# A change to a kernel

A Trainium2 kernel in raw Bass. Each change is traced through the code before it is run; then its result is given, and at the end why.

## The inputs

From the reference program:

~~~python
D_MODEL = 1024
BATCH = 1
SEQ = 1024
DEPTH = 1
DEC_BATCH = 8
DEC_SEQ = 1
PAST_LEN = 8192
PAGE_SIZE = 128
D_MIX = D_MODEL
N_HEADS_A = 8
HEAD_DIM_A = 64
N_KV_A = 2
N_HEADS_IDX = 8
HEAD_DIM_IDX = 64
TOPK_MAX = 256
Q_BLOCK = 128
N_HEADS_R = 8
DK_R = 64
DV_R = (D_MIX - N_HEADS_A * HEAD_DIM_A) // N_HEADS_R
HGRN_CHUNK = 64
D_FF = 2816
LN_EPS = 1e-5
RMS_EPS = 1e-6
DN_ALPHA = (2 * DEPTH) ** 0.25
DN_BETA = (8 * DEPTH) ** -0.25
A_Q = N_HEADS_A * HEAD_DIM_A
A_KV = N_KV_A * HEAD_DIM_A
I_Q = N_HEADS_IDX * HEAD_DIM_IDX
I_K = HEAD_DIM_IDX
I_W = N_HEADS_IDX
R_QF = N_HEADS_R * DK_R
R_V = N_HEADS_R * DV_R
SPLIT_SIZES = (A_Q, A_KV, A_KV, I_Q, I_K, I_W, R_QF, R_QF, R_V, R_V)
SPLIT_POINTS = tuple(int(s) for s in np.cumsum(SPLIT_SIZES)[:-1])
D_IN = int(sum(SPLIT_SIZES))
kernel_name = "hymba_dsa_hgrn2_macaron_deepnorm_step"
F32 = jnp.float32
~~~

The reference program's inputs, by name, type and shape:

~~~text
x_prompt: float32 [1, 1024, 1024]
x_sample: float32 [8, 1, 1024]
cache_k: float32 [1, 640, 128, 2, 64]
cache_v: float32 [1, 640, 128, 2, 64]
cache_kidx: float32 [1, 640, 128, 64]
state_hgrn: float32 [1, 8, 8, 64, 64]
page_table: int32 [8, 64]
w_in: float32 [1, 1024, 3400]
w_out: float32 [1, 1024, 1024]
hgrn_lb: float32 [2, 512]
hgrn_norm_g: float32 [1, 512]
ffn1_wg: float32 [1, 1024, 2816]
ffn1_wu: float32 [1, 1024, 2816]
ffn1_wd: float32 [1, 2816, 1024]
ffn2_wg: float32 [1, 1024, 2816]
ffn2_wu: float32 [1, 1024, 2816]
ffn2_wd: float32 [1, 2816, 1024]
ln1_g: float32 [1, 1024]
ln1_b: float32 [1, 1024]
ln2_g: float32 [1, 1024]
ln2_b: float32 [1, 1024]
ln3_g: float32 [1, 1024]
ln3_b: float32 [1, 1024]
~~~

## The kernel

This version passes the check below. Parts that the changes do not touch are left out, as marked.

~~~python
import math
from contextlib import ExitStack
import numpy as np
import concourse.bass as bass
from concourse import mybir
def build_decoder_step(nc, I, O):
    f32, u32, i32 = mybir.dt.float32, mybir.dt.uint32, mybir.dt.int32
    ALU, ACT, AX = mybir.AluOpType, mybir.ActivationFunctionType, mybir.AxisListType
    P = 128
    D = 1024
    DT = D // P
    SEQ, NB = 1024, 8
    TOK = SEQ + NB
    TG = 3
    TW = TOK // TG
    BLK = SEQ // P
    FF = 2816
    FT = FF // P
    SLAB = 256
    NSLAB = FF // SLAB
    H, HD, GRP = 8, 64, 2
    TOPK = 256
    PAGE, NPAGES, NPHYS = 128, 64, 640
    FIRST_TOPK = TOPK // P
    QB0, KB0, QI0, KI0, RQ0, RF0, RI0, RG0 = 0, 512, 768, 1280, 1352, 1864, 2376, 2888
    ALPHA = 2.0 ** 0.25
    LN_EPS, RMS_EPS = 1e-5, 1e-6
    NEG = -3.0e38
    MASKED = 1.0e30
    KSCALE = HD ** -0.5
    ctx = ExitStack()
    with ctx:
        def sb(name, shape, dt=f32):
            return ctx.enter_context(nc.sbuf_tensor(name, shape, dt))
        def sem(name):
            return ctx.enter_context(nc.semaphore(name))
        def dram(name, shape):
            return nc.dram_tensor(name, shape, f32, kind="Internal").ap()
        ACTS = sb("acts", [P, DT, TOK])
        BIG = sb("big", [P, FT * TOK])
        RING = sb("weight_ring", [P, 4, DT * SLAB])
        WD = sb("down_weights", [P, 2, FT * P])
        TMP = sb("tmp", [P, 4 * TOK])
        AUX = sb("aux", [P, 2048])
        PS = ctx.enter_context(nc.psum_tensor("ps", [P, 8, 512], f32))
        IDENT = sb("ident", [P, P])
        MEAN1 = sb("mean_ones", [P, P])
        HALF1 = sb("half_ones", [P, P])
        TRI = sb("tri", [P, P])
        ROW63 = sb("row63", [P, 2, NB])
        CAUSAL = sb("causal", [P, 2 * P])
        LEVELS = sb("level_masks", [P, 7, P], mybir.dt.uint8)
        PARAMS = sb("params", [P, 6, DT])
        LB = sb("lower_bound", [P, 4, 4])
        BITS = sb("bits", [P, 33], u32)
        IOTA = sb("iota_slots", [P, TOPK])
        SLOT = sb("slot", [P, 2])
        CAND = sb("candidate", [P, 10], u32)
        FOUND = sb("found", [P, 10], u32)
        REJ = sb("rejected", [P, 10], u32)
        CNT = sb("counts", [P, 10])
        SMALL = sb("small", [P, 240])
        PGI = sb("page_ids", [P, 4], i32)
        PGX = sb("page_rows", [P, 8, 4], u32)
        GIDX = sb("gather_rows", [P, 16], u32)
        HT = BIG[:, :].rearrange("p (f t) -> p f t", t=TOK)
        XIN = BIG[:, 0:9 * D].rearrange("p (b d) -> p b d", d=D)
        C4 = 4 * TOK
        QIT = BIG[:, 0:C4].rearrange("p (f t) -> p f t", t=TOK)
        QT = BIG[:, C4:2 * C4].rearrange("p (f t) -> p f t", t=TOK)
        RI = BIG[:, 2 * C4:2 * C4 + 4096].rearrange("p (b c) -> p b c", c=512)
        OTA, OTR = QIT, BIG[:, 2 * C4:3 * C4].rearrange("p (f t) -> p f t", t=TOK)
        RG = BIG[:, 3 * C4:3 * C4 + 9 * 512].rearrange("p (b c) -> p b c", c=512)
        o_k3 = 3 * C4 + 9 * 512
        K3 = BIG[:, o_k3:o_k3 + 3 * TOK].rearrange("p (g t) -> p g t", t=TOK)
        o_kv = o_k3 + 3 * TOK
        KV = BIG[:, o_kv:o_kv + 9 * 256].rearrange("p (b c) -> p b c", c=256)
        assert o_kv + 9 * 256 <= FT * TOK
        SQ = BIG[:, 3 * C4:3 * C4 + 2 * DT * TW].rearrange("p (u d t) -> p u d t", u=2, d=DT)
        SG = TMP[:, 0:TOK].rearrange("p (g t) -> p g t", t=TW)
        SUM = TMP[:, TOK:2 * TOK].rearrange("p (g t) -> p g t", t=TW)
        VAR = TMP[:, 2 * TOK:3 * TOK].rearrange("p (g t) -> p g t", t=TW)
        RSTD = TMP[:, 3 * TOK:4 * TOK].rearrange("p (g t) -> p g t", t=TW)
        XOUT = BIG[:, 0:2 * D].rearrange("p (u d) -> p u d", d=D)
# ... lines 85 to 107 left out
        MIX = [[(w_in, QI0, 256)], [(w_in, QI0 + 256, 256)], [(w_in, KB0, 256)], [(w_in, KI0, 72)],
# ... lines 109 to 120 left out
        EPS = SMALL[:, 232:236]
        MIXER = True
        KX = QT_ = BIG[:, C4:C4 + 4096].rearrange("p (u c) -> p u c", c=1024)
        KD = BIG[:, 2 * C4 + 2304:2 * C4 + 3072].rearrange("p (u c) -> p u c", c=384)
        KXT = BIG[:, 2 * C4:2 * C4 + 2048].rearrange("p (u c) -> p u c", c=1024)
        DPROD = BIG[:, 2 * C4 + 2048:2 * C4 + 2304].rearrange("p (u c) -> p u c", c=P)
        RELU = BIG[:, 3 * C4:3 * C4 + 2048].rearrange("p (u c) -> p u c", c=1024)
        QITOK = BIG[0:NB, 3 * C4 + 2048:3 * C4 + 2560].rearrange("p (h d) -> p h d", d=HD)
        QIPROD = BIG[0:NB, 3 * C4 + 2560:3 * C4 + 3072].rearrange("p (h d) -> p h d", d=HD)
        SCORE_AT = {b: P * sum(range(FIRST_TOPK + 1, b + 1)) for b in range(FIRST_TOPK, BLK)}
        WDF = WD[:, :, :].rearrange("p s c -> p (s c)")
        def score(b):
            return WDF[:, SCORE_AT[b]:SCORE_AT[b] + P * (b + 1)]
        o_wd = P * sum(range(FIRST_TOPK + 1, BLK + 1))
        RIS = WDF[0:NB, o_wd:o_wd + 512]
        SDEC = WDF[:, o_wd + 512:o_wd + 512 + 516].rearrange("p (g k) -> p g k", k=PAGE + 1)
        SDECF = WDF[:, o_wd + 512:o_wd + 512 + 516]
        HD3 = WDF[:, o_wd + 1028:o_wd + 1124].rearrange("p (w t b) -> p w t b", w=3, t=4)
        QB = WDF[:, o_wd + 1124:o_wd + 1252].rearrange("p (r h b) -> p r h b", r=2, h=H)
        assert o_wd + 1252 <= 2 * FT * P
        KIW = AUX[:, 0:9 * 72].rearrange("p (b c) -> p b c", c=72)
        WIS = AUX[:, 648:648 + 72].rearrange("p (b h) -> p b h", h=H)
        JUNK = BIG[:, o_kv + 2304:o_kv + 2560].bitcast(mybir.dt.uint8)
        DCMP = K3[:, 2, 9 * HD:9 * HD + 258].bitcast(mybir.dt.bfloat16).rearrange("p (g k) -> p g k", k=PAGE + 1)
        DEQ, DRK = TMP[:, 1540:2056], TMP[:, 2056:2572]
        DGT = TMP[:, 1024:1540]
        RESET = TMP[:, 2572:3088]
        o_hot = 2 * TOK
        DONE_HOT = BIG[:, o_hot:o_hot + 1024].rearrange("p (g r) -> p g r", r=TOPK)
        DRANK = BIG[:, o_hot + 1024:o_hot + 1540].rearrange("p (g k) -> p g k", k=PAGE + 1)
        DJUNK = BIG[:, o_hot + 1540:o_hot + 1540 + P]
        EQ, PRE, GT = TMP[:, 1024:2048], TMP[:, 2048:3072], TMP[:, 3072:4096]
        HQ, HF, HK = (BIG[:, TOK * i:TOK * (i + 1)] for i in range(3))
        PF, SF = BIG[:, 3 * TOK:3 * TOK + SEQ], TMP[:, 0:1024]
        LV = TMP[:, 1024:3072].rearrange("p (u t) -> p u t", t=SEQ)
        KTOK = TMP[:, 3072:4096].rearrange("p (c x) -> p c x", x=P)
        AT = AUX[:, :].rearrange("p (u c t) -> p u c t", u=2, c=BLK)
        SC = K3[:, 2, 0:9 * HD].rearrange("p (c e) -> p c e", e=HD)
        OSQ = LV[:, 0, :]
        SM = TMP[:, 0:2048].rearrange("p (u c) -> p u c", c=1024)
        PT = TMP[:, 2048:4096].rearrange("p (u c) -> p u c", c=1024)
        OTOK = AUX[:, 0:1024].rearrange("p (u c) -> p u c", c=512)
        KS = BIG[:, 2 * C4:2 * C4 + 2048].rearrange("p (j c) -> p j c", c=P)
        VS = BIG[:, 2 * C4 + 2048:2 * C4 + 4096].rearrange("p (j c) -> p j c", c=P)
        KTD = TMP[:, 0:2056].rearrange("p (b c) -> p b c", c=TOPK + 1)
        SDD = TMP[0:H, 2056:4112].rearrange("p (b c) -> p b c", c=TOPK + 1)
        PTD = AUX[:, 0:P].rearrange("p (j h) -> p j h", h=H)
        PTN = AUX[0:1, P:P + 64].rearrange("p (b h) -> p b h", h=H)
        QD = AUX[:, 192:256].rearrange("p (h b) -> p h b", b=NB)
        OD = AUX[0:H, 1024:2048].rearrange("p (b c) -> p b c", c=P)
        VN = K3[0:1, 2, 0:1024].rearrange("p (b c) -> p b c", c=P)
        S0 = BIG[:, C4:C4 + 2048].rearrange("p (t b e) -> p t b e", t=4, b=NB)
        VB = BIG[:, C4 + 2048:C4 + 4096].rearrange("p (t b e) -> p t b e", t=4, b=NB)
# ... lines 174 to 178 left out
        NORMG = sb("norm_g", [P, 512])
        WDEC = SMALL[:, 0:32].rearrange("p (g h) -> p g h", h=H)
        DCNT, GTC, PCC = SMALL[:, 32:36], SMALL[:, 36:40], SMALL[:, 40:48]
        NEED, EXCL, INCL = SMALL[:, 48:52], SMALL[:, 52:56], SMALL[:, 56:60]
        KEY, PG = SMALL[:, 64:80], SMALL[:, 80:96]
        NMX, MX = SMALL[:, 96:98], SMALL[:, 98:100]
        SUMS = SMALL[:, 104:120].rearrange("p (u h) -> p u h", h=H)
        RSUM = SMALL[:, 120:128]
        SS, SR = SMALL[:, 128:144], SMALL[:, 144:160]
        CGP, NEEDP = SMALL[:, 160:166], SMALL[:, 166:172]
        DL, SN = SMALL[0:NB, 172:180], SMALL[0:NB, 180:181]
        NF, DMX, DSUM = SMALL[0:H, 184:192], SMALL[0:H, 192:200], SMALL[0:H, 200:208]
        NFW = SMALL[0:H, 208:216]
        DSS = SMALL[0:NB, 216:224]
# ... lines 193 to 217 left out
        at_qk, at_sm, at_exp, at_tr, at_ptc, at_pv, at_on, at_ott, at_otc = (sem("at_" + x) for x in (
            "logits", "max", "exp", "turned", "pt", "pv", "normed", "out_turned", "out_copied"))
# ... lines 220 to 226 left out
        UNITS = [("f", "qi", 0 + j // 2, j % 2, tg, j) for j in range(4) for tg in range(TG)]
# ... lines 228 to 231 left out
        NRI = len(UNITS)
# ... lines 233 to 236 left out
        NBITS = 32
        EARLY = 4
        LOOPED = NBITS - 3 * EARLY
        def steps():
            return [(b, h) for b in range(BLK - 1, -1, -1) for h in range(H)]
        STEPS = steps()
        NPASS = 8
        def halves(x, h):
            v = x.rearrange("p (n s h) -> p n s h", s=2, h=h)
            return v[:, :, 0, :], v[:, :, 1, :]
# ... lines 247 to 275 left out
        def pool_mixer(pool, G, link):
            kidx_rows = I["cache_kidx"][0].rearrange("n (s k) d -> (n s) (k d)", k=16)
            def gather_keys(r):
                gp, sub = divmod(r, 8)
                if r >= 4:
                    pool.wait_ge(kx_turned, r - 3)
                pool.indirect_dma_start(KX[:, r % 4, :], None, kidx_rows,
                                        bass.IndirectOffsetOnAxis(ap=PGX[:, sub, gp:gp + 1], axis=0),
                                        bounds_check=NPHYS * 8 - 1, oob_is_err=False).then_inc(kx_in[r % 4], 16)
# ... lines 285 to 290 left out
            with nc_ok:
# ... lines 292 to 328 left out
                pool.wait_ge(unit_out, NRI)
                pool.dma_start(q_s.rearrange("(t p) b -> p t b", p=P), QT[:, :, SEQ:TOK]).then_inc(q_out, 16)
                pool.dma_start(ri_s, RIS).then_inc(ri_out, 16)
                pool.wait_ge(unit_out, N2)
# ... lines 333 to 382 left out
        def pe_mixer(pe, cols, norm_stats):
            T, M = nc.tensor.transpose, nc.tensor.matmul
            loaded = [0]
            def unit(u):
                kind, name, m, a, x, _ = UNITS[u]
                n = MIX0 + m
                if u == 0 or UNITS[u - 1][2] != m:
                    pe.wait_ge(ring_in[n % 4], reach[n])
                if u >= 3:
                    pe.wait_ge(unit_out, u - 2)
                for k in range(DT):
                    if kind == "f":
                        w = RING[:, n % 4, :].rearrange("p (k c) -> p k c", c=SLAB)
                        last = M(PS[:, u % 3, 0:TW], w[:, k, P * a:P * a + P], ACTS[:, k, cols(x)],
                                 start=k == 0, stop=k == DT - 1)
                    else:
                        rows = P if x < BLK else NB
                        w = RING[:, n % 4, 0:DT * a].rearrange("p (k c) -> p k c", c=a)
                        last = M(PS[0:rows, u % 3, 0:a], ACTS[:, k, P * x:P * x + rows], w[:, k, :],
# ... lines 402 to 405 left out
            for b in range(9):
                rows = P if b < BLK else NB
                if b >= 2:
                    pe.wait_ge(k3_ready, b - 1)
# ... lines 410 to 416 left out
            def turn_keys(r):
                pe.wait_ge(kx_in[r % 4], 16 * (r // 4 + 1))
                if r >= 2:
                    pe.wait_ge(kxt_a, r - 1)
                    pe.wait_ge(kxt_d, r - 1)
                for j in range(8):
                    last = T(PS[:, 2 * (r % 2) + j // 4, P * (j % 4):P * (j % 4) + P], KX[:, r % 4, P * j:P * j + P], IDENT[:, :])
                last.then_inc(kx_turned, 1)
            def key_logits(r):
                gp = r // 8
                pe.wait_ge(kxt_a, r + 1)
                pe.wait_ge(kxt_d, r + 1)
                if r >= 2:
                    pe.wait_ge(dix_read, 2 * r - 2)
                for j in range(8):
                    last = M(PS[:, 6 + r % 2, 32 * j:32 * j + 32], KXT[:, r % 2, P * j:P * j + P],
                             QB[:, :, :, 2 * gp:2 * gp + 2], start=True, stop=True)
                last.then_inc(dix_done, 1)
            pe.wait_ge(k3_ready, 9)
# ... lines 436 to 444 left out
            for i in range(6 * H):
                b, h = divmod(i, H)
                b += FIRST_TOPK
                if i >= 2:
                    pe.wait_ge(ix_relu, i - 1)
                rows = slice(64 * (h % 2), 64 * (h % 2) + 64)
                n = P * (b + 1)
                for c in range(0, n, 512):
                    last = M(PS[:, 4 + 2 * (i % 2) + c // 512, 0:min(512, n - c)], QIT[rows, h // 2, P * b:P * b + P],
                             K3[rows, 2, c:min(c + 512, n)], start=True, stop=True)
                last.then_inc(ix_done, 1)
            pe.wait_ge(ix_relu, 6 * H)
            def count(i):
                pe.wait_ge(dcmp_done, i + 1)
                M(PS[:, 3, 0:4], HALF1[:, :], DCNT, start=True, stop=True).then_inc(dcnt_done, 1)
            for i in range(N2 - N1):
                unit(N1 + i)
                if i % 2 == 0 and i // 2 < LOOPED:
                    count(i // 2)
            for u in range(N2, N2 + 6):
                unit(u)
            def select():
                pe.wait_ge(fin_a, 1)
                M(PS[:, 5, 0:4], HALF1[:, :], GTC, start=True, stop=True)
                M(PS[:, 5, 8:12], TRI[:, :], DRK.rearrange("p (g k) -> p g k", k=PAGE + 1)[:, :, PAGE], start=True, stop=True)\
                    .then_inc(fin_a_mm, 1)
                for u in range(N2 + 18, N2 + 21):
                    unit(u)
                pe.wait_ge(fin_b, 1)
                M(PS[:, 6, 0:4], TRI[:, :], DRK.rearrange("p (g k) -> p g k", k=PAGE + 1)[:, :, PAGE], start=True, stop=True)
                for half in range(2):
                    last = M(PS[0:H, 7, 4 * half:4 * half + 4], ROW63[:, half, :],
                             DGT.rearrange("p (g k) -> p g k", k=PAGE + 1)[:, :, PAGE], start=True, stop=True)
                last.then_inc(fin_b_mm, 1)
                for u in range(N2 + 21, N2 + 24):
                    unit(u)
                for gp in range(4):
                    pe.wait_ge(fin_c, gp + 1)
                    if gp >= 2:
                        pe.wait_ge(fin_c_read, gp - 1)
                    for sh in range(2):
                        for half in range(2):
                            rows = slice(64 * half, 64 * half + 64)
                            last = M(PS[:, 4 + 2 * (gp % 2) + half, 129 * sh:129 * sh + 129],
                                     DONE_HOT[rows, gp, P * sh:P * sh + P], DRANK[rows, gp, :], start=True, stop=True)
                    last.then_inc(fin_c_mm, 1)
                pe.wait_ge(fin_c_read, 4)
            for t in range(4):
# ... lines 493 to 498 left out
                for lv in range(NPASS):
                    if lv == 0:
                        pe.wait_ge(h_prep, t + 1)
                        if t:
                            pe.wait_ge(h_orow, t)
                    else:
                        pe.wait_ge(h_lev, 7 * t + lv)
                    for hd in range(2):
                        n = 2 * (NPASS * t + lv) + hd
                        if n >= 2:
                            pe.wait_ge(h_at, n - 1)
                        rows = slice(64 * hd, 64 * hd + 64)
                        for c in range(BLK):
                            k = (HK if lv == 0 else LV[:, lv % 2])[rows, P * c:P * c + P]
                            q = (HQ if lv == 0 else LV[:, lv % 2])[rows, P * c:P * c + P]
                            last = M(PS[:, 4 + 2 * hd + c // 4, P * (c % 4):P * (c % 4) + P], k, q, start=True, stop=True)
                        last.then_inc(h_mm, 1)
                pe.wait_ge(h_kt, t + 1)
                pe.wait_ge(h_at, 2 * NPASS * (t + 1))
                for c in range(BLK):
                    last = T(PS[:, 4 + c // 4, P * (c % 4):P * (c % 4) + P], LV[:, 0, P * c:P * c + P], IDENT[:, :])
                last.then_inc(h_kt_mm, 1)
                pe.wait_ge(h_ktok, t + 1)
                for c in range(BLK):
                    last = M(PS[:, 6 + c // 4, P * (c % 4):P * (c % 4) + P], KTOK[:, c, :], RI[:, c, P * t:P * t + P],
                             start=True, stop=True)
                last.then_inc(h_u, 1)
                for c in range(BLK):
                    if c:
                        pe.wait_ge(h_state, BLK * t + c)
                    for hd in range(2):
                        rows = slice(64 * hd, 64 * hd + 64)
                        out = PS[:, 4 + hd, HD * c:HD * c + HD]
                        e0 = P * t + HD * hd
                        last = M(out, AT[:, hd, c, :], RI[:, c, e0:e0 + HD], start=True, stop=c == 0)
                        if c:
                            last = M(out, LV[rows, 1, P * c:P * c + P], SC[rows, c, :], start=False, stop=True)
                last.then_inc(h_o, 1)
                if t == 2:
                    select()
            pe.wait_ge(h_orow, 4)
            def qk(i):
                b, h = STEPS[i]
                if i >= 2:
                    pe.wait_ge(at_sm, i - 1)
                rows = slice(64 * (h % 2), 64 * (h % 2) + 64)
                n = P * (b + 1)
                for c in range(0, n, 512):
                    last = M(PS[:, 4 + 2 * (i % 2) + c // 512, 0:min(512, n - c)], QT[rows, h // 2, P * b:P * b + P],
                             K3[rows, h // 4, c:min(c + 512, n)], start=True, stop=True)
                last.then_inc(at_qk, 1)
            def turn_probs(i):
                b, _ = STEPS[i]
                pe.wait_ge(at_exp, i + 1)
                if i:
                    pe.wait_ge(at_ptc, i)
                for j in range(b + 1):
                    last = T(PS[:, j // 4, P * (j % 4):P * (j % 4) + P], SM[:, i % 2, P * j:P * j + P], IDENT[:, :])
                last.then_inc(at_tr, 1)
            def pv(i):
                b, h = STEPS[i]
                pe.wait_ge(at_ptc, i + 1)
                if h == 0 and i:
                    pe.wait_ge(at_on, i // H)
                for j in range(b + 1):
                    c = P + HD * (h // 4)
                    last = M(PS[:, 2, HD * h:HD * h + HD], PT[:, i % 2, P * j:P * j + P], KV[:, j, c:c + HD],
                             start=j == 0, stop=j == b)
                last.then_inc(at_pv, 1)
            def turn_out_rows(bi):
                pe.wait_ge(at_on, bi + 1)
                if bi:
                    pe.wait_ge(at_otc, bi)
                for j in range(4):
                    last = T(PS[:, 3, P * j:P * j + P], OTOK[:, bi % 2, P * j:P * j + P], IDENT[:, :])
                last.then_inc(at_ott, 1)
            qk(0)
            for i in range(64):
                if i + 1 < 64:
                    qk(i + 1)
                turn_probs(i)
                if i:
                    pv(i - 1)
                if i >= H and i % H == 2:
                    turn_out_rows(i // H - 1)
            pv(63)
            turn_out_rows(7)
            pe.wait_ge(ks_in, 16 * 32)
            pe.wait_ge(at_sm, 64)
            for a in range(4):
                for j in range(4):
                    last = T(PS[:, 4 + a, P * j:P * j + P], KS[:, 4 * a + j, :], IDENT[:, :])
                last.then_inc(d_kt, 1)
            pe.wait_ge(ds_prod, 1)
            pe.wait_ge(at_otc, BLK)
            for t in range(4):
                last = M(PS[0:2, t, :], HALF1[:, 0:P:64], T2[:, t], start=True, stop=True)
            last.then_inc(ds_mm, 1)
            pe.wait_ge(d_ktc, 6)
            pe.wait_ge(qd_in, 32)
            pe.wait_ge(or2_ready, 1)
            for b in range(NB):
                last = M(PS[0:H, b, 0:TOPK + 1], QD[:, :, b], KTD[:, b, :], start=True, stop=True)
            last.then_inc(d_qk, 1)
            pe.wait_ge(d_p, 1)
# ... lines 604 to 611 left out
            for b in range(NB):
                out = PS[0:H, 6 + b // 4, P * (b % 4):P * (b % 4) + P]
                for half in range(2):
                    M(out, PTD[:, 2 * b + half, :], VS[:, 2 * b + half, :], start=half == 0, stop=False)
                last = M(out, PTN[:, b, :], VN[:, b, :], start=False, stop=True)
            last.then_inc(d_pv, 1)
            for b in range(BLK):
# ... lines 619 to 630 left out
            for d in range(DT):
# ... lines 632 to 635 left out
                for tg in range(TG):
                    if d >= 2:
                        pe.wait_ge(z_done, 24 + 3 * d + tg + 1 - 6)
                    elif d == 1 and tg == 0:
                        pe.wait_ge(d_od, 1)
                    for k in range(DT):
                        src = OTA[:, k, cols(tg)] if k < 4 else OTR[:, k - 4, cols(tg)]
                        last = M(PS[:, 3 * (d % 2) + tg, 0:TW], w[:, k, P * (d % 2):P * (d % 2) + P], src,
                                 start=k == 0, stop=k == DT - 1)
                    last.then_inc(y_done, 1)
            norm_stats(1)
        def act_mixer(act, A, link):
            act.wait_ge(lb_diff, 1)
            A(LB[:, 2, :], LB[:, 2, :], ACT.Sigmoid).then_inc(lb_sig, 1)
            def unit(u):
                kind, name, m, a, x, j = UNITS[u]
                act.wait_ge(unit_done, u + 1)
                rows = P if kind == "f" or x < BLK else NB
                width = TW if kind == "f" else a
                src = PS[0:rows, u % 3, 0:width]
                cols = slice(TW * x, TW * x + TW)
                func, scale = ACT.Copy, 1.0
                if name == "qi":
# ... lines 659 to 663 left out
                elif name == "q":
                    dst, scale = QT[:, j, cols], KSCALE
                elif name == "ri":
                    dst = RI[:, x, 256 * j:256 * j + 256] if x < BLK else RIS[:, 256 * j:256 * j + 256]
                elif name == "rg":
                    dst, func = RG[0:rows, x, 256 * j:256 * j + 256], ACT.Silu
                elif name == "rf":
                    if j and x == 0:
                        act.wait_ge(hf_free, j)
                    dst, func = HF[:, cols], ACT.Sigmoid
                else:
                    if j and x == 0:
                        act.wait_ge(hq_free, j)
                    dst = HQ[:, cols]
# ... lines 678 to 695 left out
            for u in range(N1, N2 + 6):
                if UNITS[u][1] == "rg" and UNITS[u - 1][1] == "ri":
                    act.wait_ge(ix_acc, 6 * H)
                    act.wait_ge(sn_ready, 1)
# ... lines 700 to 716 left out
            def expo(i):
                b, h = STEPS[i]
                act.wait_ge(at_sm, i + 1)
                if h == 0 and i >= 2 * H:
                    act.wait_ge(at_on, i // H - 1)
                s = SM[:, i % 2, 0:P * (b + 1)]
                A(s, s, ACT.Exp, bias=NMX[:, i % 2:i % 2 + 1], accum_out=SUMS[:, (i // H) % 2, h:h + 1])\
                    .then_inc(at_exp, 1)
            def copy(i):
                b, h = STEPS[i]
                n = P * (b + 1)
                act.wait_ge(at_tr, i + 1)
                if i >= 2:
                    act.wait_ge(at_pv, i - 1)
                A(PT[:, i % 2, 0:n], PS[:, 0:2, :].rearrange("p u c -> p (u c)")[:, 0:n], ACT.Copy).then_inc(at_ptc, 1)
            def out_rows(bi):
                b = BLK - 1 - bi
                act.wait_ge(at_ott, bi + 1)
                A(OTA[:, :, P * b:P * b + P], PS[:, 3, :].rearrange("p (k t) -> p k t", t=P), ACT.Copy).then_inc(at_otc, 1)
            expo(0)
            for i in range(64):
                if i + 1 < 64:
                    expo(i + 1)
                copy(i)
                if i >= H and i % H == 2:
                    out_rows(i // H - 1)
            out_rows(7)
# ... lines 744 to 775 left out
        def dve_mixer(dve, V, link, step, residual, norm):
            dve.wait_ge(lb_sig, 1)
            V.tensor_scalar(LB[:, 3, :], LB[:, 2, :], -1.0, 1.0, ALU.mult, ALU.add).then_inc(lb_ready, 1)
            def turned(b):
                rows = P if b < BLK else NB
                dve.wait_ge(k_turned, b + 1)
                V.tensor_copy(K3[:, :, P * b:P * b + rows],
                              PS[:, 4 + b % 2, 0:3 * P].rearrange("p (g t) -> p g t", t=P)[:, :, 0:rows]).then_inc(k3_ready, 1)
# ... lines 784 to 807 left out
            def reduce_keys(r):
                gp, sub = divmod(r, 8)
                dve.wait_ge(dix_done, r + 1)
                for half in range(2):
                    rows = slice(64 * half, 64 * half + 64)
                    ps = PS[rows, 6 + r % 2, 0:256].rearrange("p (k h s) -> p k h s", h=H, s=2)[:, :, :, half]
                    V.scalar_tensor_tensor(DPROD[rows, r % 2, :].rearrange("p (k h) -> p k h", h=H), ps, 0.0,
                                           WDEC[rows, gp:gp + 1, :].to_broadcast([64, 16, H]),
                                           ALU.max, ALU.mult).then_inc(dix_read, 1)
                dve.wait_ge(dix_read, 2 * r + 2)
                V.tensor_reduce(SDEC[:, gp, 16 * sub:16 * sub + 16],
                                DPROD[:, r % 2, :].rearrange("p (k h) -> p k h", h=H), AX.X, ALU.add).then_inc(dix_red, 1)
# ... lines 820 to 827 left out
            for i in range(6 * H):
# ... lines 829 to 834 left out
                if h == 0:
                    V.tensor_scalar(s, r, WIS[:, b, 0:1], None, ALU.mult).then_inc(ix_acc, 1)
                else:
                    V.scalar_tensor_tensor(s, r, WIS[:, b, h:h + 1], s, ALU.mult, ALU.add).then_inc(ix_acc, 1)
            link(V.memset(CAND[:, :], 0))
# ... lines 840 to 843 left out
            PER = 12
# ... lines 845 to 859 left out
                def chain(ins, j):
                    ins.then_inc(dve_step, 1)
                    dve.wait_ge(dve_step, PER * i + (base + j))
                one_bit(i, chain)
            step[0] += PER * LOOPED
            def select():
                th = cand[:, 6:10].unsqueeze(2).to_broadcast([P, 4, PAGE + 1])
                g3 = lambda x: x.rearrange("p (g k) -> p g k", k=PAGE + 1)
                link(V.tensor_tensor(g3(DGT), SDEC, th, ALU.is_gt))
                link(V.tensor_reduce(GTC, g3(DGT), AX.X, ALU.add))
                link(V.tensor_tensor(g3(DEQ), SDEC, th, ALU.is_equal))
                link(V.memset(RESET, 1.0))
                link(V.memset(g3(RESET)[:, :, 0:1], 0.0))
                V.tensor_tensor_scan(DRK, RESET, DEQ, 0.0, ALU.mult, ALU.add).then_inc(fin_a, 1)
                dve.wait_ge(fin_a_mm, 1)
                link(V.tensor_copy(PCC, PS[:, 5, 0:12].rearrange("p (a b) -> p a b", b=4)[:, 0:3:2, :]))
                link(V.tensor_scalar(NEED, PCC[:, 0:4], -1.0, float(TOPK), ALU.mult, ALU.add))
                link(V.tensor_tensor(NEED, NEED, PCC[:, 4:8], ALU.subtract))
                link(V.tensor_tensor(g3(DRK), g3(DRK), NEED.unsqueeze(2).to_broadcast([P, 4, PAGE + 1]), ALU.is_le))
                link(V.tensor_tensor(DRK, DRK, DEQ, ALU.mult))
                link(V.tensor_tensor(DGT, DGT, DRK, ALU.add))
                V.tensor_tensor_scan(DRK, RESET, DGT, 0.0, ALU.mult, ALU.add).then_inc(fin_b, 1)
                dve.wait_ge(fin_b_mm, 1)
                link(V.tensor_copy(EXCL, PS[:, 6, 0:4]))
                link(V.tensor_copy(NF.rearrange("p (g u) -> p u g", u=2), PS[0:H, 7, 0:8].rearrange("p (u g) -> p u g", u=2)))
                link(V.tensor_tensor(INCL, EXCL, g3(DRK)[:, :, PAGE], ALU.add))
                link(V.tensor_tensor(DRANK[:, :, 0:PAGE], g3(DRK)[:, :, 0:PAGE],
                                     EXCL.unsqueeze(2).to_broadcast([P, 4, PAGE]), ALU.add))
                link(V.tensor_copy(DRANK[:, :, PAGE], PGI[:, :]))
                for gp in range(4):
                    hot = DONE_HOT[:, gp, :]
                    link(V.tensor_scalar(hot, IOTA[:, :], EXCL[:, gp:gp + 1], None, ALU.is_gt))
                    V.scalar_tensor_tensor(hot, IOTA[:, :], INCL[:, gp:gp + 1], hot, ALU.is_le, ALU.mult).then_inc(fin_c, 1)
                for gp in range(4):
                    dve.wait_ge(fin_c_mm, gp + 1)
                    both = PS[:, 4 + 2 * (gp % 2):6 + 2 * (gp % 2), 0:258].rearrange("p u (s k) -> p u s k", k=129)
                    for sh in range(2):
                        bank = both[:, :, sh, :]
                        for half in range(2):
                            j = 2 * (2 * gp + half) + sh
                            link(V.tensor_scalar(DJUNK, bank[:, half, 0:PAGE], SLOT[:, sh:sh + 1], 0.0, ALU.is_lt, ALU.add,
                                                 accum_out=KEY[:, j:j + 1]))
                        dst = PG.rearrange("p (g u s) -> p g u s", u=2, s=2)[:, gp, :, sh]
                        last = V.tensor_copy(dst, bank[:, :, PAGE])
                        if sh == 0:
                            link(last)
                    last.then_inc(fin_c_read, 1)
                dve.wait_ge(fin_c_read, 4)
                link(V.scalar_tensor_tensor(PG, PG, float(PAGE), KEY, ALU.mult, ALU.add))
                link(V.tensor_scalar(KEY, KEY, float(PAGE), 1.0e6, ALU.is_ge, ALU.mult))
                V.tensor_tensor(GIDX[:, :], PG, KEY, ALU.add).then_inc(gidx_ready, 1)
                for b in range(FIRST_TOPK, BLK):
                    j, n, s = b - FIRST_TOPK, P * (b + 1), score(b)
                    T_ = cand[:, j:j + 1]
                    link(V.tensor_scalar(GT[:, 0:n], s, T_, 0.0, ALU.is_gt, ALU.add, accum_out=CGP[:, j:j + 1]))
                    link(V.tensor_scalar(EQ[:, 0:n], s, T_, None, ALU.is_equal))
                    link(V.tensor_scalar(NEEDP[:, j:j + 1], CGP[:, j:j + 1], -1.0, float(TOPK), ALU.mult, ALU.add))
                    link(V.tensor_tensor_scan(PRE[:, 0:n], EQ[:, 0:n], EQ[:, 0:n], 0.0, ALU.add, ALU.max))
                    link(V.scalar_tensor_tensor(EQ[:, 0:n], PRE[:, 0:n], NEEDP[:, j:j + 1], EQ[:, 0:n], ALU.is_le, ALU.mult))
                    link(V.scalar_tensor_tensor(GT[:, 0:n], GT[:, 0:n], -1.0, EQ[:, 0:n], ALU.add, ALU.add))
                    link(V.tensor_scalar(s, GT[:, 0:n], MASKED, None, ALU.mult))
            for t in range(4):
# ... lines 922 to 932 left out
                def level(lv):
                    h = 1 << (lv - 1)
                    dst, kk, qq, pf, sf = (halves(x, h) for x in (LV[:, lv % 2], HK[:, 0:SEQ], HQ[:, 0:SEQ], PF, SF))
                    if lv >= 3:
                        dve.wait_ge(h_mm, 2 * (NPASS * t + lv - 1))
                    V.tensor_tensor(dst[0], kk[0], sf[0], ALU.mult)
                    V.tensor_tensor(dst[1], qq[1], pf[1], ALU.mult).then_inc(h_lev, 1)
                    n = SEQ // (2 * h)
                    link(V.tensor_tensor(sf[0], sf[0], pf[1][:, :, h - 1:h].to_broadcast([P, n, h]), ALU.mult))
                    link(V.tensor_tensor(pf[1], pf[1], pf[0][:, :, h - 1:h].to_broadcast([P, n, h]), ALU.mult))
                def mask(lv):
                    for hd in range(2):
                        dve.wait_ge(h_mm, 2 * (NPASS * t + lv) + hd + 1)
                        ps = PS[:, 4 + 2 * hd:6 + 2 * hd, :].rearrange("p u (c t) -> p (u c) t", t=P)
                        if lv == 0:
                            m = IDENT[:, :].unsqueeze(1).to_broadcast([P, BLK, P])
                            V.tensor_tensor(AT[:, hd], ps, m, ALU.mult).then_inc(h_at, 1)
                        else:
                            m = LEVELS[:, lv - 1, :].unsqueeze(1).to_broadcast([P, BLK, P])
                            dve.wait_ge(h_at, 2 * (NPASS * t + lv) + hd - 1)
                            V.copy_predicated(AT[:, hd], m, ps).then_inc(h_at, 1)
                if t:
                    dve.wait_ge(h_osq, t)
                level(1)
                if t < 3:
                    for i in range(LOOPED + EARLY * t, min(LOOPED + EARLY * t + EARLY, NBITS)):
                        one_bit(i, lambda ins, j: link(ins))
                mask(0)
# ... lines 961 to 972 left out
                for c in range(BLK):
                    for hd in range(2):
                        rows = slice(64 * hd, 64 * hd + 64)
                        u = PS[rows, 6 + c // 4, P * (c % 4) + HD * hd:P * (c % 4) + HD * hd + HD]
                        last = V.scalar_tensor_tensor(SC[rows, c + 1, :], SC[rows, c, :], PF[rows, P * c + P - 1:P * c + P],
# ... lines 978 to 986 left out
                link(V.reciprocal(SR, SR))
                dve.wait_ge(rg_ready, 9)
                rg = RG[:, 0:BLK, P * t:P * t + P].rearrange("p c (u e) -> p u c e", e=HD)
                for hd in range(2):
                    r = SR.rearrange("p (u c) -> p u c", u=2)[:, hd].unsqueeze(2).to_broadcast([P, BLK, HD])
                    last = V.tensor_tensor(rg[:, hd], rg[:, hd], r, ALU.mult)
                link(last)
                for hd in range(2):
                    last = V.tensor_tensor(rg[:, hd], rg[:, hd], PS[:, 4 + hd, :].rearrange("p (c e) -> p c e", e=HD), ALU.mult)
                last.then_inc(h_orow, 1)
                if t == 2:
                    dve.wait_ge(h_orow, 3)
                    select()
            dve.wait_ge(h_orow, 4)
            def biggest(i):
                b, h = STEPS[i]
                n = P * (b + 1)
                dve.wait_ge(at_qk, i + 1)
                if i >= 2:
                    dve.wait_ge(at_tr, i - 1)
                bias = score(b) if b >= FIRST_TOPK else CAUSAL[:, P * (1 - b):2 * P]
                ps = PS[:, 4 + 2 * (i % 2):6 + 2 * (i % 2), :].rearrange("p u c -> p (u c)")[:, 0:n]
                link(V.tensor_tensor_reduce(SM[:, i % 2, 0:n], ps, bias, 1.0, NEG, ALU.add, ALU.max,
                                            accum_out=MX[:, i % 2:i % 2 + 1]))
                V.tensor_scalar(NMX[:, i % 2:i % 2 + 1], MX[:, i % 2:i % 2 + 1], -1.0, None, ALU.mult).then_inc(at_sm, 1)
            def normalise(bi):
                dve.wait_ge(at_pv, H * (bi + 1))
                dve.wait_ge(at_exp, H * (bi + 1))
                if bi >= 2:
                    dve.wait_ge(at_ott, bi - 1)
                link(V.reciprocal(RSUM, SUMS[:, bi % 2, :]))
                V.tensor_tensor(OTOK[:, bi % 2, :].rearrange("p (h d) -> p h d", d=HD),
                                PS[:, 2, :].rearrange("p (h d) -> p h d", d=HD),
                                RSUM.unsqueeze(2).to_broadcast([P, H, HD]), ALU.mult).then_inc(at_on, 1)
            for i in range(64):
                biggest(i)
                if i and i % H == 0:
                    normalise(i // H - 1)
            normalise(7)
            dve.wait_ge(at_tr, 64)
            for g in range(GRP):
                rows = slice(64 * g, 64 * g + 64)
                V.tensor_copy(KTD[rows, :, TOPK:TOPK + 1], K3[rows, g, SEQ:TOK].unsqueeze(2)).then_inc(d_ktc, 1)
            dve.wait_ge(s0_in, 64)
            dve.wait_ge(vb_in, 16 * 8)
# ... lines 1032 to 1079 left out
        def _(sp):
            sp.dma_start(XIN[:, 0:BLK, :], I["x_prompt"][0].rearrange("(b p) d -> p b d", p=P)).then_inc(x_loaded, 16)
            sp.dma_start(XIN[0:NB, BLK, :], I["x_sample"][:, 0, :]).then_inc(x_loaded, 16)
            def ring(n, parts):
                if 4 <= n < MIX0 + 4:
                    sp.wait_ge(up_done, 6 * ((n - 4) // 2 + 1))
                elif n >= MIX0 + 4:
                    m = n - 4 - MIX0
                    if m < 14:
                        sp.wait_ge(unit_done, max(u for u in range(len(UNITS)) if UNITS[u][2] == m) + 1)
                    else:
                        sp.wait_ge(y_done, 24 + 6 * (m - 13))
                at = 0
# ... lines 1093 to 1110 left out
                def slab(s, odd):
                    for u, w in enumerate((wg, wu)):
                        if u == 0:
                            sp.wait_ge(up_done, 6 * s + (66 * ff - 6))
                        sp.dma_start(RING[:, 2 * odd + u, :].rearrange("p (k c) -> p k c", c=SLAB),
                                     w[:, :, bass.ds(s * SLAB, SLAB)]).then_inc(ring_in[2 * odd + u], 16)
# ... lines 1117 to 1131 left out
        def _(pe):
            def turn_in():
                pe.wait_ge(consts, 1)
                pe.wait_ge(x_loaded, 32)
                for b in range(9):
                    rows = P if b < BLK else NB
                    for half in range(2):
                        u = 2 * b + half
# ... lines 1140 to 1146 left out
            def cols(tg):
                return slice(TW * tg, TW * tg + TW)
            def up_slab(ff, s, odd, first):
                for j in range(2):
                    for tg in range(TG):
                        for u in range(2):
                            if j == 0 and tg == 0:
                                base = reach[ITEM0[ff] + 2 * odd + u]
                                pe.wait_ge(ring_in[2 * odd + u], 8 * (s - odd) + base)
                            if not (first and j == 0) and u == 0:
                                pe.wait_ge(h_done, 66 * ff + 6 * s + (3 * j - 3 + tg + 1))
                            w = RING[:, 2 * odd + u, :].rearrange("p (k c) -> p k c", c=SLAB)
# ... lines 1159 to 1163 left out
            def ffn(ff):
                ln = 2 * ff
                up_slab(ff, 0, 0, True)
                with pe.Fori(0, NSLAB // 2) as i:
                    up_slab(ff, 2 * i + 1, 1, False)
                    up_slab(ff, 2 * i + 2, 0, False)
                pe.wait_ge(h_done, 66 * ff + 3 * FT)
                def down(d, slot, first):
                    pe.wait_ge(wd_in[slot], 8 * (d - slot) + (16 * (4 * ff + 1)))
                    w = WD[:, slot, :].rearrange("p (f c) -> p f c", c=P)
                    for tg in range(TG):
                        if not first:
                            pe.wait_ge(z_done, 24 * ln + 3 * d + (tg + 1 - 6))
                        for f in range(FT):
                            last = nc.tensor.matmul(PS[:, 3 * slot + tg, 0:TW], w[:, f, :], HT[:, f, cols(tg)],
                                                    start=f == 0, stop=f == FT - 1)
                        last.then_inc(y_done, 1)
                down(0, 0, True)
                down(1, 1, True)
                with pe.Fori(1, DT // 2) as i:
                    down(2 * i, 0, False)
                    down(2 * i + 1, 1, False)
                norm_stats(ln)
            def norm_stats(n):
                def mean(tg):
                    pe.wait_ge(ln_sum, 24 * n + DT * TG - TG + tg + 1)
                    nc.tensor.matmul(PS[:, tg, 0:TW], MEAN1[:, :], SUM[:, tg, :], start=True, stop=True)\
                        .then_inc(ln_mean, 1)
                def var(tg):
                    pe.wait_ge(ln_vs, 3 * n + tg + 1)
                    nc.tensor.matmul(PS[:, 3 + tg, 0:TW], MEAN1[:, :], VAR[:, tg, :], start=True, stop=True)\
                        .then_inc(ln_var, 1)
                for tg in range(TG):
# ... lines 1197 to 1199 left out
            def turn_out():
                for b in range(9):
                    rows = P if b < BLK else NB
                    for half in range(2):
                        u = 2 * b + half
                        if u >= 8:
                            pe.wait_ge(y_copied, u - 7)
                        for k in range(4):
                            last = nc.tensor.transpose(PS[0:rows, u % 8, k * P:k * P + P],
                                                       ACTS[:, 4 * half + k, b * P:b * P + rows], IDENT[:, :])
                        last.then_inc(y_turned, 1)
# ... lines 1211 to 1222 left out
        def _(act):
            A = nc.scalar.activation
            step = [0]
            def link(ins):
                step[0] += 1
                ins.then_inc(act_step, 1)
                act.wait_ge(act_step, step[0])
# ... lines 1230 to 1232 left out
                def silu(s, j, tg, first):
                    act.wait_ge(up_done, 66 * ff + 6 * s + (3 * j + tg + 1))
                    if not first:
                        act.wait_ge(h_done, 66 * ff + 6 * s + (3 * j + tg + 1 - 3))
                    A(SG[:, tg, :], PS[:, tg, 0:TW], ACT.Silu).then_inc(silu_done, 1)
# ... lines 1238 to 1245 left out
                def square(tg):
                    act.wait_ge(ln_xc, 3 * n + tg + 1)
                    if tg == 2:
                        act.wait_ge(ln_vs, 3 * n + 1)
                    A(SQ[:, tg % 2], ACTS[:, :, TW * tg:TW * tg + TW], ACT.Square).then_inc(ln_sq, 1)
                def sd(tg):
                    act.wait_ge(ln_var, 3 * n + tg + 1)
                    A(RSTD[:, tg, :], PS[:, 3 + tg, 0:TW], ACT.Sqrt, bias=EPS[:, (0, 1, 0)[n]:(0, 1, 0)[n] + 1])\
                        .then_inc(ln_sd, 1)
                def gain(tg):
                    act.wait_ge(ln_n, 3 * n + tg + 1)
                    for d in range(DT):
                        a = ACTS[:, d, TW * tg:TW * tg + TW]
                        last = A(a, a, ACT.Identity, scale=PARAMS[:, 2 * n, d:d + 1], bias=PARAMS[:, 2 * n + 1, d:d + 1])
                    last.then_inc(ln_done, 1)
# ... lines 1261 to 1287 left out
        def _(dve):
            V = nc.vector
            step = [0]
            def link(ins):
                step[0] += 1
                ins.then_inc(dve_step, 1)
                dve.wait_ge(dve_step, step[0])
# ... lines 1295 to 1301 left out
            def residual(n, d, tg, slot, factor):
                dve.wait_ge(y_done, 24 * n + 3 * d + (tg + 1))
                a = ACTS[:, bass.ds(d, 1), TW * tg:TW * tg + TW].rearrange("p o t -> p (o t)")
                V.scalar_tensor_tensor(a, a, factor, PS[:, 3 * slot + tg, 0:TW], ALU.mult, ALU.add)\
                    .then_inc(z_done, 1)
            def ffn(ff):
                def hidden(s, j, tg):
                    dve.wait_ge(silu_done, 66 * ff + 6 * s + (3 * j + tg + 1))
                    out = HT[:, bass.ds(2 * s + j, 1), TW * tg:TW * tg + TW].rearrange("p o t -> p (o t)")
                    V.tensor_tensor(out, SG[:, tg, :], PS[:, 3 + tg, 0:TW], ALU.mult).then_inc(h_done, 1)
# ... lines 1312 to 1322 left out
                def group(tg):
                    return ACTS[:, :, TW * tg:TW * tg + TW]
                def centre(tg):
                    dve.wait_ge(ln_mean, 3 * n + tg + 1)
                    dve.wait_ge(ln_sum, 24 * n + DT * TG)
                    V.tensor_tensor(group(tg), group(tg), PS[:, tg:tg + 1, 0:TW].to_broadcast([P, DT, TW]),
                                    ALU.subtract).then_inc(ln_xc, 1)
                def sqsum(tg):
                    dve.wait_ge(ln_sq, 3 * n + tg + 1)
                    V.tensor_reduce(VAR[:, tg, :], SQ[:, tg % 2].rearrange("p d t -> p t d"), AX.X, ALU.add)\
                        .then_inc(ln_vs, 1)
                def scale(tg):
                    dve.wait_ge(ln_sd, 3 * n + tg + 1)
                    link(V.reciprocal(RSTD[:, tg, :], RSTD[:, tg, :]))
                    V.tensor_tensor(group(tg), group(tg), RSTD[:, tg:tg + 1, :].to_broadcast([P, DT, TW]),
                                    ALU.mult).then_inc(ln_n, 1)
# ... lines 1339 to 1355 left out
        def _(pool):
            G = nc.gpsimd
            step = [0]
            def link(ins):
                step[0] += 1
                ins.then_inc(pool_step, 1)
                pool.wait_ge(pool_step, step[0])
# ... lines 1363 to 1374 left out
            def sums(n):
                for d in range(DT):
                    for tg in range(TG):
                        pool.wait_ge(z_done, 24 * n + 3 * d + tg + 1)
                        a = ACTS[:, d, TW * tg:TW * tg + TW]
                        if d == 0:
                            G.tensor_copy(SUM[:, tg, :], a).then_inc(ln_sum, 1)
                        else:
                            pool.wait_ge(ln_sum, 24 * n + 3 * d - 3 + tg + 1)
                            G.tensor_tensor(SUM[:, tg, :], SUM[:, tg, :], a, ALU.add).then_inc(ln_sum, 1)
# ... lines 1385 to 1397 left out
_INS = ["x_prompt", "x_sample", "cache_k", "cache_v", "cache_kidx", "state_hgrn", "page_table", "w_in", "w_out",
        "hgrn_lb", "hgrn_norm_g", "ffn1_wg", "ffn1_wu", "ffn1_wd", "ffn2_wg", "ffn2_wu", "ffn2_wd",
        "ln1_g", "ln1_b", "ln2_g", "ln2_b", "ln3_g", "ln3_b"]
_OUTS = [("y_prompt", (1, 1024, 1024)), ("y_sample", (8, 1, 1024)), ("k_prompt", (1, 1, 1024, 2, 64)),
# ... lines 1402 to 1404 left out
def kernel(**inputs):
# ... lines 1406 to 1409 left out
    for name in _INS:
        a = np.ascontiguousarray(inputs[name])
        arrays[name] = a
        ins[name] = nc.dram_tensor(name, a.shape, mybir.dt.from_np(a.dtype), kind="ExternalInput").ap()
    for name, shape in _OUTS:
        outs[name] = nc.dram_tensor("out_" + name, shape, mybir.dt.float32, kind="ExternalOutput").ap()
# ... lines 1416 to 1419 left out
~~~

## The check

Each version is built for the chip and then run in the instruction-level simulator with its race detector on. The run must end, and the outputs must be finite and agree with the reference within bounds. A version can fail by a data race, a semaphore race, a deadlock, NaN or inf, wrong values, a read of memory that it has not written, or a refusal by the build. The simulator fills memory that was never written with NaN and refuses most reads of bytes that still belong to an earlier tile.

## Change 1, to the kernel above

~~~diff
--- before.py
+++ after.py
@@ -537,16 +537,19 @@
                 if t == 2:
                     select()
             pe.wait_ge(h_orow, 4)
-            def qk(i):
-                b, h = STEPS[i]
-                if i >= 2:
-                    pe.wait_ge(at_sm, i - 1)
-                rows = slice(64 * (h % 2), 64 * (h % 2) + 64)
+            def qk_pair(q):
+                b, h = STEPS[2 * q]
                 n = P * (b + 1)
+                if q:
+                    pe.wait_ge(at_sm, 2 * q if n > 512 or STEPS[2 * q - 1][0] > 3 else 2 * q - 2)
                 for c in range(0, n, 512):
-                    last = M(PS[:, 4 + 2 * (i % 2) + c // 512, 0:min(512, n - c)], QT[rows, h // 2, P * b:P * b + P],
-                             K3[rows, h // 4, c:min(c + 512, n)], start=True, stop=True)
-                last.then_inc(at_qk, 1)
+                    for e in range(2):
+                        rows = slice(64 * e, 64 * e + 64)
+                        k0 = 4 + 2 * e + (c // 512 if n > 512 else q % 2)
+                        last = M(PS[:, k0, 0:min(512, n - c)], QT[rows, h // 2, P * b:P * b + P],
+                                 K3[rows, h // 4, c:min(c + 512, n)], start=True, stop=True)
+                        if c + 512 >= n:
+                            last.then_inc(at_qk, 1)
             def turn_probs(i):
                 b, _ = STEPS[i]
                 pe.wait_ge(at_exp, i + 1)
@@ -572,11 +575,11 @@
                 for j in range(4):
                     last = T(PS[:, 3, P * j:P * j + P], OTOK[:, bi % 2, P * j:P * j + P], IDENT[:, :])
                 last.then_inc(at_ott, 1)
-            qk(0)
+            qk_pair(0)
             for i in range(64):
-                if i + 1 < 64:
-                    qk(i + 1)
                 turn_probs(i)
+                if i % 2 == 0 and i + 2 < 64:
+                    qk_pair(i // 2 + 1)
                 if i:
                     pv(i - 1)
                 if i >= H and i % H == 2:
@@ -1005,7 +1008,8 @@
                 if i >= 2:
                     dve.wait_ge(at_tr, i - 1)
                 bias = score(b) if b >= FIRST_TOPK else CAUSAL[:, P * (1 - b):2 * P]
-                ps = PS[:, 4 + 2 * (i % 2):6 + 2 * (i % 2), :].rearrange("p u c -> p (u c)")[:, 0:n]
+                k0 = 4 + 2 * (i % 2) + (0 if n > 512 else i // 2 % 2)
+                ps = PS[:, k0:k0 + (2 if n > 512 else 1), :].rearrange("p u c -> p (u c)")[:, 0:n]
                 link(V.tensor_tensor_reduce(SM[:, i % 2, 0:n], ps, bias, 1.0, NEG, ALU.add, ALU.max,
                                             accum_out=MX[:, i % 2:i % 2 + 1]))
                 V.tensor_scalar(NMX[:, i % 2:i % 2 + 1], MX[:, i % 2:i % 2 + 1], -1.0, None, ALU.mult).then_inc(at_sm, 1)
~~~

### Trace

1. The diff, hunk by hunk.
 - Hunk 1 replaces `qk(i)` by `qk_pair(q)`. It issues the logits of steps 2q and 2q+1 together, with the two row halves `64*e` interleaved inside each 512-column chunk. It touches PSUM banks 4 to 7, reads `QT` and `K3`, waits on `at_sm` and increments `at_qk`.
 - Hunk 2 changes the TensorE loop. `qk_pair(0)` comes before it; inside, `turn_probs(i)` is first, then on even i `qk_pair(i // 2 + 1)`, then `pv(i - 1)`.
 - Hunk 3 changes the PSUM view in `biggest(i)`: start bank `k0`, and one or two banks.

2. Hunk 1, step numbering. `STEPS` runs b from 7 to 0 with h from 0 to 7, so step i has b = 7 - i // 8 and h = i % 8. Pair q has an even h in `STEPS[2 * q]` and h+1 beside it, with the same b. `h // 2` is the same for both heads, and so is `h // 4`, since an even h and h+1 never straddle 4. `rows = slice(64 * e, 64 * e + 64)` equals the old `64 * (h % 2)` for each head. The operands are the right ones.

3. Hunk 1, banks. Does the writer's bank match the reader's?
 - q=0: b=7, n=1024. e=0 writes banks 4 and 5; e=1 writes banks 6 and 7. `biggest(0)` has k0 = 4 and two banks; `biggest(1)` has k0 = 6 and two banks.
 - q=16: i=32, b=3, n=512. e=0 writes bank 4 + 16%2 = 4, e=1 bank 6. `biggest(32)` has k0 = 4 + 0 + 16%2 = 4, one bank, 512 columns.
 - q=17: banks 5 and 7. `biggest(34)` has k0 = 4 + 17%2 = 5 and `biggest(35)` has 7.
 - q=31: i=62, b=0, n=128. Banks 5 and 7; `biggest(63)` has k0 = 4 + 2 + 1 = 7.
 The views agree for every pair.

4. Hunk 1, row tiles. The Trainium skill (PSUM page) says TensorE writes from different row tiles into one bank and quadrant collide. Here e=0 uses only banks 4 and 5, and e=1 only banks 6 and 7, in every pair. `turn_probs` uses banks 0 and 1, `pv` bank 2 and `turn_out_rows` bank 3. No bank is shared between the two tiles.

5. Hunk 1, `at_qk`. The increment sits on the last chunk, `if c + 512 >= n`. For n=1024 the order is c=0 e=0, c=0 e=1, c=512 e=0 (+1), c=512 e=1 (+1). Could `at_qk >= 2q+1` pass before e=0's first chunk has landed? The TensorE page of the Trainium skill states that matmuls start and complete in program order, so both e=0 chunks are in PSUM by that increment. VectorE then reads banks 4 and 5 while e=1 may still be writing 7, which is a different bank.

6. Hunk 1, reuse of the banks. `pe.wait_ge(at_sm, 2 * q if n > 512 or STEPS[2 * q - 1][0] > 3 else 2 * q - 2)`.
 - Wide pair: all of `biggest(0..2q-1)` done, so both earlier readers are finished. The `at_sm` increment follows a `link` on the reading `tensor_tensor_reduce`, so it covers the read.
 - q=16: `STEPS[31][0]` is 4, so the wait is 32 and every wide pair has been read.
 - q=17: `STEPS[33][0]` is 3, so the wait is 32; banks 5 and 7 were last read by pair 15. Safe.
 - q=18: the wait is 34, so pair 16 has been read from banks 4 and 6. Safe.
 No overwrite race is open. For wide pairs the wait is stricter than before: the old `qk(i)` waited only for `at_sm >= i - 1`.

7. Hunk 2, first trips by hand. Does the stricter wait always get its signal?
 - Before the loop: `qk_pair(0)` gives at_qk = 2. VectorE runs `biggest(0)` and `biggest(1)`, so at_sm = 2.
 - i=0: `turn_probs(0)` needs at_exp 1, from `expo(0)`, which needs at_sm 1. `qk_pair(1)` needs at_sm 2. It is met, and at_qk becomes 4.
 - i=1: `turn_probs(1)` needs at_exp 2 and at_ptc 1; `copy(0)` comes after `expo(1)` and needs at_tr 1. Met. `pv(0)` needs at_ptc 1.
 - i=2: `qk_pair(2)` needs at_sm 4, so `biggest(3)`, which needs at_qk 4 and at_tr 2. Both have been issued by then. Met.
 - i=6: `qk_pair(4)` needs at_sm 8, so `biggest(7)`, which needs at_qk 8 and at_tr 6. Met; at_qk becomes 10.
 - i=7: `turn_probs(7)`, then `pv(6)`, after which at_pv = 7.

8. The trip i=8, where the batch of rows changes. VectorE's loop is `biggest(i)` followed by `if i and i % H == 0: normalise(i // H - 1)`. At its i=8, `biggest(8)` needs at_qk 9 and at_tr 7; both are met and at_sm = 9. Then comes `normalise(0)`, which begins with `dve.wait_ge(at_pv, H * (bi + 1))`, that is at_pv >= 8. Only after `normalise(0)` does VectorE reach `biggest(9)`, the tenth increment of at_sm.

9. TensorE at i=8: `turn_probs(8)` needs at_exp 9, from `expo(8)`, which needs at_sm 9 (its `at_on` wait applies only from i = 16), and at_ptc 8, from `copy(7)`, which needs at_tr 8 and at_pv 6. Met. Then, since 8 is even and 10 < 64, `qk_pair(5)` comes. `STEPS[10]` is b=6, n = 896 > 512, so the wait is at_sm >= 10. The matmul that would raise at_pv to 8 is in `pv(7)`, which follows on the same queue: `if i: pv(i - 1)`.

10. Can anything else supply either count? `at_pv` is incremented only in `pv`, at seven so far. `at_sm` is incremented only in `biggest`, at nine so far. TensorE sits at at_sm >= 10 ahead of `pv(7)`; VectorE sits at at_pv >= 8 ahead of `biggest(9)`. ScalarE sits in `expo(9)` at at_sm >= 10. The cycle is closed and has no timing in it.

11. Did the former order have this? `qk(9)` at i=8 waited for at_sm >= 8, already given by `biggest(7)`, so `pv(7)` was reached. The raised count and the place ahead of `pv` make the cycle together.

12. Remaining places. Narrow pairs would wait 2q-2 and would not need the step after a `normalise`; the run does not reach them. `SM`, `NMX` and `SUMS` keep their waits. The left-out parts of `unit`, `one_bit` and the norms run before or after this stretch and issue no instruction between the quoted loop lines.

13. Weighing. Banks, views, row tiles and increments are consistent, and no race was found ahead of the ninth trip. The one fault is certain on every schedule: at i=8 `qk_pair(5)` waits for `biggest(9)`, which stands behind `normalise(0)`, which waits for `pv(7)`, which stands behind `qk_pair(5)`. The forecast is that the run will stop there in a deadlock.

Verdict before the run: it deadlocks (chance of passing: 2 in 100).

### Result

The version deadlocked.

~~~text
DeadlockException: Deadlock detected!
simulate(): machine quiescent with 43 timeline(s) still parked — deadlock:
  core 0 I-10045: parked on SemWait { wait: SyncWait { sync_type: semaphore, id: 213, ant_name: Some("at_out_copied"), wait_mode: sem_ge_imm, wait_value: Some(8), wait_reg: None }, receive_overhead_ns: 35 }
  core 0 I-162: parked on SemWait { wait: SyncWait { sync_type: semaphore, id: 115, ant_name: Some("y_done"), wait_mode: sem_ge_imm, wait_value: Some(30), wait_reg: None }, receive_overhead_ns: 0 }
  core 0 I-3909: parked on SemWait { wait: SyncWait { sync_type: semaphore, id: 206, ant_name: Some("at_max"), wait_mode: sem_ge_imm, wait_value: Some(10), wait_reg: None }, receive_overhead_ns: 29 }
[cut]
~~~

## Trying a fix

Steps 8 to 10 found this: `at_max` is `at_sm`, and its parked count of 10 is what both `qk_pair(5)` and `expo(9)` need. The repair must put `pv(7)` ahead of that wait; a lowered count would uncover banks not yet read.

~~~diff
--- before.py
+++ after.py
@@ -579,8 +579,8 @@
             for i in range(64):
                 turn_probs(i)
+                if i:
+                    pv(i - 1)
                 if i % 2 == 0 and i + 2 < 64:
                     qk_pair(i // 2 + 1)
-                if i:
-                    pv(i - 1)
                 if i >= H and i % H == 2:
                     turn_out_rows(i // H - 1)
~~~

At i=8 `pv(7)` now raises `at_pv` to 8, which releases `normalise(0)` and then `biggest(9)`. On even trips away from a batch boundary, `biggest(i + 1)` needs `at_qk` i+2 and `at_tr` i, both given earlier; at the later boundaries `pv(i - 1)` raises `at_pv` to i for `normalise`, as at i=8. `pv(i - 1)` needs `copy(i - 1)`, which no later pair holds back. `turn_out_rows` supplies `at_ott` well before it is needed. Banks and counts stay as traced; the remaining risk is a fault beyond the ninth trip that the deadlock hid. Chance of passing: 93 in 100.

The patched version passed the check.

The passing run confirms that with `pv(i - 1)` ahead of `qk_pair(i // 2 + 1)` all 64 steps end with right values; the patched version was not run on a chip. The patch cures the fault, and the paired logits, banks and `at_sm` counts stay. No new wait comes ahead of `qk_pair`: `turn_probs(i)` has already waited for `at_ptc` >= i, the count that `pv(i - 1)` asks for, and on even trips i - 1 is odd, so the `at_on` wait of `pv` does not apply. The pair only stands behind the matmuls of `pv(i - 1)`. The sentence before the run that the repair "must put `pv(7)` ahead of that wait" is too strong: by the printed waits, VectorE could instead run each `normalise` one step later, after `biggest(9)` in place of `biggest(8)` for the first, which also opens the cycle. That was not run.

## Why change 1 failed

The rule comes from the code: a wait holds back everything later in its engine's stream, so no wait may stand ahead of the work that its own count depends on. Before the change, the count asked for ahead of `pv(7)` was one that `biggest(7)` gives before `normalise(0)`. A chip would hang too, since the debugging page of the Trainium skill lists unsatisfiable semaphore waits as a cause of hangs; not run.

The trace in hindsight. Steps 8 to 10 decided it, and step 11 gives the right contrast.

Step 6 is only half right in "For wide pairs the wait is stricter than before". For the odd step of a pair the old wait was `at_sm` >= 2q, the same value as now; only the even step, formerly 2q - 1, is stricter. What matters is the count asked for ahead of `pv(7)`: it was 8, for `qk(9)`, and is 10 in the change, for `qk_pair(5)`. The old `qk(11)` already waited for 10, but at i = 10, behind `pv(7)`.

Step 12 is false in "Narrow pairs would wait 2q-2" for q = 16, which is narrow and waits for 32, as step 6 says. Its conclusion stands, since `biggest(31)` gives that count before `normalise(3)`.

The run of the patched version goes through the bank and view layout of steps 3 to 6 with the race detector on and reports nothing against it.

To carry over. When a change merges two steps under one wait, find where the producer of the raised count stands in its own engine's stream, and check at each batch boundary that what that stream waits for is not queued behind the new wait.
